# A change to a kernel

A Trainium2 kernel in Tile. Each change is traced through the code before it is run; then its result is given, and at the end why.

## The inputs

From the reference program:

~~~python
D_MODEL = 1024
BATCH = 1
SEQ = 512
DEPTH = 1
DEC_BATCH = 8
DEC_SEQ = 4
PAST_LEN = 4096
PAGE_SIZE = 128
D_CONV = D_MODEL
CONV_W = 31
HEAD_N = 64
N_HEADS = D_MODEL // HEAD_N
D_R = N_HEADS * HEAD_N
R_DECAY = 64
R_ICLR = 64
R_GATE = 128
N_SHIFT = 3 * D_R + R_DECAY + R_ICLR + R_GATE
N_IN = 2 * D_CONV + N_SHIFT + 2 * D_MODEL
D_FF = 4 * D_MODEL
RMS_EPS = 1e-6
LN_EPS = 1e-5
GN_EPS = 64e-5
kernel_name = "conformer_rwkv7_gated_hybrid_step"
_drawn_inputs = setup_inputs
def setup_inputs(seed: int = 0) -> dict:
    key = jax.random.key(seed)
    ks = jax.random.split(key, 40)
    f32 = jnp.float32
    nrm = lambda i, shape, s: (jax.random.normal(ks[i], shape, f32) * s)
    gain = lambda i, shape: 1.0 + nrm(i, shape, 0.05)
    L = DEPTH
    return {
        "x_prompt": nrm(0, (BATCH, SEQ, D_MODEL), 1.0),
        "x_sample": nrm(1, (DEC_BATCH, DEC_SEQ, D_MODEL), 1.0),
        "state_conv": nrm(2, (L, DEC_BATCH, CONV_W - 1, D_CONV), 0.5),
        "state_shift": nrm(3, (L, DEC_BATCH, D_MODEL), 1.0),
        "state_wkv": nrm(4, (L, DEC_BATCH, N_HEADS, HEAD_N, HEAD_N), 1.0),
        "pre_mix_g": gain(5, (L, D_MODEL)),
        "post_mix_g": gain(6, (L, D_MODEL)),
        "pre_ffn_g": gain(7, (L, D_MODEL)),
        "post_ffn_g": gain(8, (L, D_MODEL)),
        "w_in": nrm(9, (L, D_MODEL, N_IN), D_MODEL ** -0.5),
        "conv_w": nrm(10, (L, CONV_W, D_CONV), CONV_W ** -0.5),
        "conv_b": nrm(11, (L, D_CONV), 0.02),
        "conv_ln_g": gain(12, (L, D_CONV)),
        "conv_ln_b": nrm(13, (L, D_CONV), 0.02),
        "w_conv_out": nrm(14, (L, D_CONV, D_MODEL), D_CONV ** -0.5),
        "shift_mu": jax.random.uniform(ks[15], (L, N_SHIFT), f32),
        "decay_base": -1.0 + nrm(16, (L, D_R), 0.5),
        "w_decay_up": nrm(17, (L, R_DECAY, D_R), 0.1),
        "iclr_base": nrm(18, (L, D_R), 0.1),
        "w_iclr_up": nrm(19, (L, R_ICLR, D_R), 0.1),
        "w_gate_up": nrm(20, (L, R_GATE, D_R), R_GATE ** -0.5),
        "k_k": 0.85 + nrm(21, (L, N_HEADS, HEAD_N), 0.05),
        "k_a": gain(22, (L, N_HEADS, HEAD_N)),
        "r_k": nrm(23, (L, N_HEADS, HEAD_N), 0.1),
        "lnx_g": gain(24, (L, D_R)),
        "lnx_b": nrm(25, (L, D_R), 0.02),
        "w_rwkv_out": nrm(26, (L, D_R, D_MODEL), D_R ** -0.5),
        "w_out": nrm(27, (L, D_MODEL, D_MODEL), D_MODEL ** -0.5),
        "w_ff_up": nrm(28, (L, D_MODEL, D_FF), D_MODEL ** -0.5),
        "w_ff_down": nrm(29, (L, D_FF, D_MODEL), D_FF ** -0.5),
    }
def setup_inputs(seed=0):
    import zlib
    import numpy as np
    out = dict(_drawn_inputs(seed))
    spreads = {}
    factors = {'conv_ln_b': 4.848, 'k_k': 4.028, 'lnx_b': 5.97}
    for name, (base, spread) in spreads.items():
        noise = np.random.default_rng([zlib.crc32(name.encode()), seed]).standard_normal(out[name].shape)
        drawn = base * np.exp(spread * noise) if base else spread * noise
        out[name] = __import__('jax').numpy.asarray(drawn.astype(out[name].dtype))
    for name, factor in factors.items():
        out[name] = (out[name] * factor).astype(out[name].dtype)
    return out
~~~

## The kernel

This version passes the check below. Parts that the changes do not touch are left out, as marked.

~~~python
import math
from contextlib import ExitStack, nullcontext
import concourse.bass as bass
import concourse.tile as tile
from concourse import mybir
from concourse._compat import with_exitstack
F32 = mybir.dt.float32
F32R = mybir.dt.float32r
AF = mybir.ActivationFunctionType
ALU = mybir.AluOpType
MULT, ADD, SUB = ALU.mult, ALU.add, ALU.subtract
D = 1024
KT = 8
T = 512
NB = 8
TS = 4
N2 = T + NB * TS
N1 = N2 + NB
NPAIR = 8
C = 64
NC = T // C
CW = 31
EXT = CW - 1 + T + NB * (CW - 1 + TS)
SEG = CW - 1 + TS
RMS_EPS, LN_EPS, GN_EPS, KK_EPS = 1e-6, 1e-5, 64e-5, 1e-24
CDEC = math.exp(-0.5)
NFP, NFIRST, NPG, UB = 44, 6, 2, 2
CP, HP, HN = 300, 900, 130
LOOK, PUMP, WB, WL, WR = 1, 5, 2, 2, 2
PE = mybir.EngineType.PE
SEQ = "K0RWvg12 KvRWg3 KvRWg KvRWg4 KvRWg KvRWg5 KvRW6 K7RW89 abcdef".split()
SHARE = 1.0
S1 = ((0, 276), (276, 276))
S2 = ((0, 272), (272, 272))
VECS = [("pre_mix_g", 8), ("post_mix_g", 8), ("pre_ffn_g", 8), ("post_ffn_g", 8), ("conv_b", 8),
        ("conv_ln_g", 8), ("conv_ln_b", 8), ("decay_base", 8), ("iclr_base", 8), ("k_k", 8),
        ("k_a", 8), ("r_k", 8), ("lnx_g", 8), ("lnx_b", 8), ("shift_mu", 26)]
VOFF = {}
# ... lines 39 to 42 left out
NV = _o
CONSTS = [("ident", 128), ("mask", 128), ("maskS", 64), ("maskK", 128), ("maskB", 64), ("blk1", 128), ("cent", 128), ("blkm", 128),
          ("avg", 128), ("bmask", 8), ("eye", 256), ("scan", N2)]
COFF = {}
# ... lines 47 to 50 left out
NCONST = _o
@with_exitstack
def hybrid_step(ctx: ExitStack, tc: tile.TileContext, xT, hist, s0, win, wco, wro, wo, wup, wdn, lora,
                vecs, convw, cst, yo, convo, shifto, wkvp, wkvs):
    nc = tc.nc
    PSUM = bass.MemoryType.PSUM
# ... lines 57 to 59 left out
    def st2(out, in0, in1, op):
        stt(out=out, in0=in0, scalar=1.0, in1=in1, op0=MULT, op1=op)
    cp = ctx.enter_context(tc.tile_pool(name="cp", bufs=1))
    pg = ctx.enter_context(tc.tile_pool(name="pg", bufs=16))
    cg = ctx.enter_context(tc.tile_pool(name="cg", bufs=8))
    cv = ctx.enter_context(tc.tile_pool(name="cv", bufs=1))
    wp = ctx.enter_context(tc.tile_pool(name="wp", bufs=WB))
    pl = ctx.enter_context(tc.tile_pool(name="pl", bufs=3, space=PSUM))
    dr = ctx.enter_context(tc.tile_pool(name="dr", bufs=1, space=bass.MemoryType.DRAM))
    vt = cp.tile([128, NV], F32, name="vt")
    nc.scalar.dma_start(vt, vecs)
    cs = cp.tile([128, NCONST], F32, name="cs")
    cw = cp.tile([128, KT, CW], F32, name="cw")
    omu = cp.tile([128, 26], F32, name="omu")
    ts(omu, vt[:, VOFF["shift_mu"]:VOFF["shift_mu"] + 26], -1.0, 1.0, MULT, ADD)
    oka = cp.tile([128, 8], F32, name="oka")
    ts(oka, vt[:, VOFF["k_a"]:VOFF["k_a"] + 8], -1.0, 1.0, MULT, ADD)
    epst = cp.tile([128, 6], F32, name="epst")
    for i, e in enumerate((RMS_EPS, LN_EPS, GN_EPS, -KK_EPS, KK_EPS * 2.0 ** 20, 10 * math.log(2.0))):
        nc.vector.memset(epst[:, i:i + 1], e)
    rms_eps, ln_eps, gn_eps, kk_neg, kk_eps, kk_log = (epst[:, i:i + 1] for i in range(6))
    def vec(name, j):
        o = VOFF[name] + j
        return vt[:, o:o + 1]
    nvt = cp.tile([128, NV], F32, name="nvt")
    ts(nvt, vt, -1.0, None, MULT)
    def nvec(name, j):
        o = VOFF[name] + j
        return nvt[:, o:o + 1]
    def rsqrt(rs, x, eps, t):
        tact(LNEXP, rs, x, AF.Ln, bias=eps)
        tact(LNEXP, rs, rs, AF.Exp, scale=-0.5)
        act(t, rs, AF.Square, scale=math.sqrt(0.5))
        stt(out=t, in0=x, scalar=eps, in1=t, op0=ADD, op1=MULT)
        stt(out=rs, in0=t, scalar=1.5, in1=rs, op0=SUB, op1=MULT)
    def con(name):
        o = COFF[name]
        return cs[:, o:o + dict(CONSTS)[name]]
    ident, mask, maskS = con("ident"), con("mask"), con("maskS")
    def wload(src, paged=None, lower=nc.vector):
        raw = wp.tile([128, KT * 128], F32, name="raw", tag="raw", bufs=WR)
        nc.sync.dma_start(raw, src.rearrange("p k c -> p (k c)"))
        if paged is None:
            parts = [(wp.tile([128, KT * 128], F32R, name="whi", tag="whi"),
                      wp.tile([128, KT * 128], F32R, name="wlo", tag="wlo", bufs=WL))]
        else:
            parts = [tuple(paged.tile([128, N2], F32R, name=n, tag="pg") for n in ("wh", "wl")) for _ in range(2)]
        n = KT // len(parts)
        out = []
        for i, (hi, lo) in enumerate(parts):
            r = raw[:, i * n * 128:(i + 1) * n * 128]
            hi, lo = hi[:, 0:n * 128], lo[:, 0:n * 128]
# ... lines 112 to 115 left out
    def part_steps(w, xs, s, o, m, evac, pool, tag):
        n = len(w)
        ps = pool.tile([128, 512], F32, name=tag, tag=tag)[:, 0:m]
        for k in range(n):
            (whi, wlo), (xhi, xlo) = w[k], xs[k]
            for i, (a, b) in enumerate(((whi, xhi), (whi, xlo), (wlo, xhi))):
                nc.tensor.matmul(ps, a, b[:, o:o + m], start=k == 0 and i == 0, stop=k == n - 1 and i == 2)
            if k == n - 1:
                evac(s, ps, o, m)
            yield 0.375, 0.0
    def part_mm(*args):
        for _ in part_steps(*args):
            pass
    def linear(w, xs, split, evac, pool=pl, tag="lin"):
        for s, (o, m) in enumerate(split):
            part_mm(w, xs, s, o, m, evac, pool, tag)
    def f32sum(lhsT, x, split, evac, pool, tag):
        for s, (o, m) in enumerate(split):
            ps = pool.tile([128, 512], F32, name=tag, tag=tag)[:, 0:m]
            nc.tensor.matmul(ps, lhsT, x[:, o:o + m], start=True, stop=True)
            evac(s, ps, o, m)
    def split_hl(hi, lo, src):
        nc.scalar.copy(hi, src)
        tt(out=lo, in0=src, in1=hi.bitcast(F32), op=SUB)
    def pair_hl(pool, tag="pg", tagl=None):
        n = N1 if pool is pg else N2
        return (pool.tile([128, n], F32R, name="xh", tag=tag), pool.tile([128, n], F32R, name="xl", tag=tagl or tag))
    def hilo(src, n, pool, tag="pg", tagl=None):
        hi, lo = pair_hl(pool, tag, tagl)
        split_hl(hi[:, 0:n], lo[:, 0:n], src)
        return hi, lo
    order = [40, 41, 8, 0, 9]
    nxt = dict(g=10, v=1)
    for p, spec in enumerate(SEQ):
        for b in spec:
            if b in nxt:
                order.append(nxt[b])
                nxt[b] += 1
            elif b in "KRW":
                order.append(dict(K=24, R=16, W=32)[b] + p)
            else:
                order.append(50 + int(b, 16) if int(b, 16) < KT else 34 + int(b, 16))
    ready = []
    def win_steps(i, split, evac):
        n = len(done)
        assert order[n] == i
        while len(ready) < min(n + LOOK + 1, len(order)):
            ready.append(wload(win[order[len(ready)]], lower=nc.gpsimd))
        done.append(i)
        for s, (o, m) in enumerate(split):
            yield from part_steps(ready[n], h, s, o, m, evac, pl, "lin")
        pump(PUMP)
    def win_linear(*args):
        for _ in win_steps(*args):
            pass
    done = []
    lastact, tset = [None], [None]
    def tables(name):
        if tset[0] != name:
            with tc.issue_after(ins(lastact[0])) if lastact[0] is not None else nullcontext():
                lastact[0] = nc.scalar.preload_act_table_set(name)
            tset[0] = name
        return tc.issue_after(ins(lastact[0]))
    def tact(name, *args, **kw):
        with tables(name):
            lastact[0] = act(*args, **kw)
        return lastact[0]
    SIG, LN, EXP, LNEXP = "sigmoid_and_others", "natural_log", "exp_and_others", "natural_log_exp_and_others"
    h = [pair_hl(pg) for _ in range(KT)]
    with tc.tile_pool(name="p0", bufs=1) as p0, tc.tile_pool(name="q0", bufs=1, space=PSUM) as q0:
        start = tables(LNEXP)
        x = p0.tile([128, KT, N1], F32, name="x")
        for o, m in S1:
            for k in range(0, KT, 2):
                nc.sync.dma_start(x[:, k:k + 2, o:o + m], xT[:, k:k + 2, o:o + m])
            ready.append(wload(win[order[len(ready)]]))
        avg = p0.tile([128, 128], F32, name="avg")
        nc.vector.memset(avg, 1.0 / D)
        rs, rt = (p0.tile([128, N1], F32, name=n) for n in ("rs", "rt"))
        hfs = [p0.tile([128, N1], F32, name=f"hf{k}") for k in range(KT)]
        with start:
            for s, (o, m) in enumerate(S1):
                q = slice(o, o + m)
                ps = q0.tile([128, 512], F32, name=f"ss{s}")
                for k in range(KT):
                    sq = p0.tile([128, 276], F32, name="sq", bufs=4)
                    act(sq, x[:, k, q], AF.Square)
                    nc.tensor.matmul(ps[:, 0:m], avg, sq, start=k == 0, stop=k == KT - 1)
                rsqrt(rs[:, q], ps[:, 0:m], rms_eps, rt[:, q])
            nc.sync.dma_start(cs, cst)
            nc.sync.dma_start(cw, convw)
            for s, (o, m) in enumerate(S1):
                q = slice(o, o + m)
                for k in range(KT):
# ... lines 210 to 216 left out
    o_dr = dr.tile([KT, 128, N2], F32, name="o_dr")
    g_dr = dr.tile([2 * KT, 128, N2], F32, name="g_dr")
    def sv(t):
        return t[:, T:N2].rearrange("p (b t) -> p b t", t=TS)
    cts, convs = [], []
    def conv(j, u):
        c = cg.tile([128, N2], F32, name="c", tag="cg")
# ... lines 224 to 229 left out
        for b in range(0, NB, 4):
            u0 = u[:, CW - 1 + T + b * SEG:EXT]
            win_ = bass.AP(tensor=u0.tensor, offset=u0.offset, ap=[u0.ap[0], [SEG, 4], [1, TS], [1, CW]])
            cx = cv.tile([128, 4, TS, CW], F32, name="cx")
# ... lines 234 to 238 left out
    def pump(n):
        for _ in range(n):
            with tc.high_priority(offset=-CP):
                while convs and next(convs[0][1], None) is None:
                    convs.pop(0)
    def gate(j):
        i = 50 + j if j < KT else 34 + j
        g = cv.tile([128, N2], F32, name="g", tag="g")
        yield from win_steps(i, S2, lambda s, ps, o, m: nc.scalar.copy(g[:, o:o + m], ps))
        nc.sync.dma_start(g_dr[j], g[:, 0:N2])
    with ExitStack() as c1:
        P = lambda name, bufs: c1.enter_context(tc.tile_pool(name=name, bufs=bufs))
        p1 = P("p1", 1)
        p2 = P("p2", 2)
        qb = c1.enter_context(tc.tile_pool(name="qb", bufs=1, space=PSUM))
        qc = c1.enter_context(tc.tile_pool(name="qc", bufs=1, space=PSUM))
        page = lambda tag, pool=p1, dt=F32: pool.tile([128, N2], dt, name=tag, tag=tag)
        aux, ytx = dict(pool=qc, tag="aux"), dict(pool=qc, tag="yt")
        D64 = p1.tile([128, NC, 64], F32, name="D64")
        MT = p1.tile([128, NC, 2, 64], F32, name="MT")
        up = [p1.tile([128, 2, 128], F32R, name=f"up{n}") for n in "hl"]
        for z in (D64, MT, *(t.bitcast(F32) for t in up)):
            nc.gpsimd.memset(z, 0.0)
        maskD = p1.tile([128, 2, 2, 64], F32, name="maskD")
        nc.gpsimd.memset(maskD, 0.0)
        maskP = p1.tile([128, 2, 64], F32, name="maskP")
        nc.gpsimd.memset(maskP, 0.0)
        first16 = p1.tile([128, 1], F32, name="first16")
# ... lines 267 to 275 left out
        zar = p1.tile([128, NB, 16], F32, name="zar")
        nc.gpsimd.memset(zar, 0.0)
        zbk = p1.tile([128, 2, 64], F32, name="zbk")
        nc.gpsimd.memset(zbk, 0.0)
        vpad = p1.tile([128, 2, 64], F32, name="vpad")
        nc.gpsimd.memset(vpad, 0.0)
        def mixer(j, dst):
            nc.vector.memset(dst[:, 0:1], 0.0)
            mu, om = vec("shift_mu", j), omu[:, j:j + 1]
            def evac(s, ps, o, m):
                if s == 0:
                    act(dst[:, 1:m + 1], ps, AF.Copy, scale=mu)
                    stt(out=dst[:, 0:m], in0=ps, scalar=om, in1=dst[:, 0:m], op0=MULT, op1=ADD)
                else:
                    n = T - o
                    pv = ps[:, n:n + NB * TS].rearrange("p (b t) -> p b t", t=TS)
                    act(dst[:, o + 1:T], ps[:, 0:n - 1], AF.Copy, scale=mu)
                    act(sv(dst)[:, :, 1:TS], pv[:, :, 0:TS - 1], AF.Copy, scale=mu)
                    act(sv(dst)[:, :, 0], ps[:, n + NB * TS:m], AF.Copy, scale=mu)
                    stt(out=dst[:, o:N2], in0=ps[:, 0:N2 - o], scalar=om, in1=dst[:, o:N2], op0=MULT, op1=ADD)
            return evac
        ldf, lgf = page("t0", cv), page("t1", cv)
        evs = mixer(24, ldf), mixer(25, lgf)
        for i, (o, m) in enumerate(S1):
            for w, evac in zip(ready, evs):
                part_mm(w, h, i, o, m, evac, pl, "lin")
        done += order[:2]
        tact(SIG, ldf[0:64, 0:N2], ldf[0:64, 0:N2], AF.Tanh)
        ld = hilo(ldf[:, 0:N2], N2, p1, "ldh", "ldl")
        tact(SIG, lgf[:, 0:N2], lgf[:, 0:N2], AF.Sigmoid)
        lg = hilo(lgf[:, 0:N2], N2, p1, "lgh", "lgl")
        glu = dict(g=0, v=0)
        def glu_sig():
            if "fresh" in glu:
                j, sg = glu.pop("fresh")
                tact(SIG, sg[:, 0:N2], sg[:, 0:N2], AF.Sigmoid)
                seen.add(("sig", j))
        def glu_gate(j):
            sg = page("gsg", cv)
            glu["fresh"], glu["sg"] = (j, sg), sg
            yield from win_steps(8 + j, S2, lambda s, ps, o, m: nc.scalar.copy(sg[:, o:o + m], ps))
        def glu_val(j, sg):
            while convs and convs[0][0] <= j - UB:
                pump(1)
            u = cv.tile([128, EXT], F32, name="u", bufs=UB)
            nc.gpsimd.memset(u[:, 0:CW - 1], 0.0)
            useg = u[:, CW - 1 + T:EXT]
            nc.sync.dma_start(useg, hist[:, j, :])
            def evac(s, ps, o, m):
                n = min(m, T - o)
                tt(out=u[:, CW - 1 + o:CW - 1 + o + n], in0=ps[:, 0:n], in1=sg[:, o:o + n], op=MULT)
                if s:
                    tt(out=useg.rearrange("p (b f) -> p b f", f=SEG)[:, :, CW - 1:SEG],
                       in0=ps[:, n:m].rearrange("p (b t) -> p b t", t=TS), in1=sv(sg), op=MULT)
            yield from win_steps(j, S2, evac)
            nc.sync.dma_start(convo[j], u[:, T:EXT])
            convs.append((j, conv(j, u)))
        ch3 = lambda t: t[:, 0:T].rearrange("p (c t) -> p c t", c=NC)
        H = (slice(0, 64), slice(64, 128))
        pgs, fs, ys, seen = {}, {}, {}, set()
        def sum_steps(lhsT, x, evac, pool, tag):
            for s, (o, m) in enumerate(S2):
                ps = pool.tile([128, 512], F32, name=tag, tag=tag)[:, 0:m]
                nc.tensor.matmul(ps, lhsT, x[:, o:o + m], start=True, stop=True)
                evac(s, ps, o, m)
                yield 0.46, 0.0
        def front(p):
            glu_sig()
            lraw = page("k2")[:, 0:256]
            nc.sync.dma_start(lraw, lora[p])
            for i in range(2):
                split_hl(up[0][H[i], i, :], up[1][H[i], i, :], lraw[H[i], 0:128])
            lhi = p2.tile([128, 128], F32R, name="lhi")
            llo = p2.tile([128, 128], F32R, name="llo")
            split_hl(lhi, llo, lraw[:, 128:256])
            ap_ = p1.tile([128, 2 * N2], F32, name="ap", tag="ap")
            sg, a, pin = page("sg"), ap_[:, 0:N2], ap_[:, N2:2 * N2]
            for i, (d, b) in enumerate(((sg, "decay_base"), (a, "iclr_base"))):
                for s, (o, m) in enumerate(S2):
                    yield from part_steps([(up[0][:, i], up[1][:, i])], [ld], s, o, m,
                                          lambda s, ps, o, m: tact(SIG, d[:, o:o + m], ps, AF.Sigmoid, bias=vec(b, p)),
                                          qc, "aux")
            nc.vector.tensor_tensor_scan(sg[:, 0:N2], con("scan"), sg[:, 0:N2], 0.0, MULT, ADD)
            ep = p1.tile([128, NC * (C + 1) + 40], F32, name="ep")
            e0 = NC * (C + 1)
# ... lines 361 to 364 left out
            yield ("K", p)
            k = pgs["k"]
            k2 = page("k2")
            act(k2[:, 0:N2], k[:, 0:N2], AF.Square, scale=vec("k_k", p))
            yield 0.0, 1.2
            rs = page("rs")
            yield from sum_steps(con("blk1"), k2, lambda s, ps, o, m: act(rs[:, o:o + m], ps, AF.Relu, bias=kk_neg), **aux)
            tact(LN, rs[:, 0:N2], rs[:, 0:N2], AF.Ln, scale=2.0 ** 20, bias=kk_eps)
            tact(EXP, rs[:, 0:N2], rs[:, 0:N2], AF.Exp, scale=-0.5, bias=kk_log)
            tact(EXP, pin[:, 0:N2], sg[:, 0:N2], AF.Exp, scale=CDEC)
            tact(EXP, epp[:, :, 1:C + 1], ch3(sg), AF.Exp, scale=-CDEC)
            tact(EXP, eps[:, :, 1:TS + 1], sv(sg), AF.Exp, scale=-CDEC)
            seen.add(("exp", p))
            kk = page("kk")
            stt(out=kk[:, 0:N2], in0=k[:, 0:N2], scalar=vec("k_k", p), in1=rs[:, 0:N2], op0=MULT, op1=MULT)
            kp = page("k2")
            act(kp[:, 0:N2], a[:, 0:N2], AF.Identity, scale=vec("k_a", p), bias=oka[:, p:p + 1])
            st2(kp[:, 0:N2], k[:, 0:N2], kp[:, 0:N2], MULT)
            st2(a[:, 0:N2], a[:, 0:N2], pin[:, 0:N2], MULT)
            if p:
                yield ("tok", p - 1)
            BK = p1.tile([128, NC, 2, 64], F32, name="BK")
            LR = p2.tile([128, NC, 2, 2, 64], F32, name="LR")
            mul2 = (lambda out, in0, in1: st2(out, in0, in1, MULT),
                    lambda out, in0, in1: nc.gpsimd.tensor_tensor(out=out, in0=in0, in1=in1, op=MULT))
            for i, mul in enumerate(mul2):
                q, z = H[i], H[1 - i]
                nc.gpsimd.memset(LR[z, :, :, i, :], 0.0)
                mul(BK[q, :, i, :], ch3(kk)[q], ch3(a)[q])
                mul(BK[q, :, 1 - i, :], ch3(kp)[q], ch3(pin)[q])
                mul(LR[q, :, 0, i, :], ch3(kk)[q], epp[q, :, 0:C])
            yield 0.0, 5.0
            yield ("R", p)
            r = pgs["r"]
            for i, mul in enumerate(mul2):
                q = H[i]
                mul(LR[q, :, 1, i, :], ch3(r)[q], epp[q, :, 1:C + 1])
            rk = k
            stt(out=rk[:, 0:N2], in0=r[:, 0:N2], scalar=vec("r_k", p), in1=kp[:, 0:N2], op0=MULT, op1=MULT)
            yield 0.0, 3.0
            NQ = p2.tile([128, NC, 2, 2, 64], F32, name="NQ")
            nd = p1.tile([128, NC, 32], F32, name="nd")
            for g in range(2):
                c4 = slice(4 * g, 4 * g + 4)
                ps = qb.tile([128, 4, 2, 2, 64], F32, name="pb", tag="pb")
                for c in range(4):
                    nc.tensor.matmul(ps[:, c], BK[:, 4 * g + c], LR[:, 4 * g + c], start=True, stop=True)
                    if c < 3:
                        yield 0.43, 0.0
                for w in range(4):
                    q = slice(32 * w, 32 * w + 32)
                    nc.scalar.copy(nd[q, c4], ps[q, :, 0, w // 2, 32 * (w % 2):32 * (w % 2) + 32])
                tt(out=NQ[:, c4], in0=ps, in1=maskD.unsqueeze(1).to_broadcast([128, 4, 2, 2, 64]), op=MULT)
                for i in range(2):
                    z = H[1 - i]
                    tt(out=LR[z, c4, :, i, :], in0=ps[z, :, :, i, :], op=MULT,
                       in1=mask[z].rearrange("p (a t) -> p a t", a=2).unsqueeze(1).to_broadcast([64, 4, 2, 64]))
                yield 0.43, 3.0
            pc = p2.tile([128, NC], F32, name="pc")
            nc.scalar.copy(pc, epp[:, :, C])
            ar = p1.tile([128, 2, 32], F32, name="ar")
            a3 = ar.rearrange("p a (b t) -> p a b t", t=TS)
            st2(a3[:, 0], sv(kk), eps[:, :, 0:TS], MULT)
            st2(a3[:, 1], sv(r), eps[:, :, 1:TS + 1], MULT)
            for i in range(2):
                q = H[i]
                nc.scalar.copy(zar[q, :, 8 * i:8 * i + 8].rearrange("p b (a t) -> p a b t", a=2), a3[q])
                for e, (m0, m1) in enumerate(((kk, a), (kp, pin))):
                    nc.gpsimd.tensor_tensor(out=zbk[q, i, 32 * e:32 * e + 32], in0=m0[q, T:N2], in1=m1[q, T:N2],
                                            op=MULT)
            epS = p1.tile([128, NB], F32, name="epS")
            nc.scalar.copy(epS, eps[:, :, TS])
            f = fs[p] = dict(LR=LR, NQ=NQ, BK=BK, pc=pc, lhi=lhi, llo=llo, ar=ar, epS=epS)
            ys[p] = p2.tile([128, N2], F32, name="y")
            seen.add(("front", p))
            yield from inverse(p, NQ, nd)
        def value(p):
            f, v, rk = fs[p], pgs["v"], pgs["k"]
            bon = f["bon"] = p2.tile([128, N2], F32, name="bon")
            yield from sum_steps(con("blk1"), rk, lambda s, ps, o, m: tt(out=bon[:, o:o + m], in0=ps,
                                                                       in1=v[:, 64 + o:64 + o + m], op=MULT), **aux)
            seen.add(("bon", p))
            nc.scalar.copy(vpad[:, :, 32:64], v[:, 64 + T:64 + N2].unsqueeze(1).to_broadcast([128, 2, 32]))
        def inverse(p, NQ, nd):
            nt = p1.tile([128, 2 * N2], F32, name="nt", tag="ap")[:, 0:1024].rearrange("p (s t) -> p s t", s=32)
            nc.vector.transpose(nt.rearrange("p s t -> p t s"),
                                nd.rearrange("p c t -> p t c").unsqueeze(3).to_broadcast([128, 32, NC, 4]))
            R = p1.tile([128, 8, 32], F32, name="R")
            nc.scalar.copy(R, con("eye").rearrange("p (j t) -> p j t", j=8))
            half = lambda t, d, o, n: bass.AP(tensor=t.tensor, offset=t.offset + o, ap=[t.ap[0], [d, 2], *n])
            for s in range(15):
                nj, n = s // 4 + 1, 15 - s
                tmp = p1.tile([128, 64], F32, name="rt")
                tv = tmp[:, 0:2 * nj * n].rearrange("p (a j t) -> p a j t", a=2, j=nj)
                rv = half(R, 144, s + 1, [[32, nj], [1, n]])
                tt(out=tv, in0=half(R, 144, s, [[32, nj], [0, n]]),
                   in1=half(nt, 528, 33 * s + 1, [[0, nj], [1, n]]), op=MULT)
                tt(out=rv, in0=rv, in1=tv, op=SUB)
            td = p1.tile([128, NC, 32], F32, name="td", tag="nd")
            nc.vector.transpose(td.rearrange("p c (j g) -> p j c g", g=4), R.rearrange("p j t -> p (j t)"))
            rd = p1.tile([128, NC, 32], F32, name="rd", tag="R")
            nc.vector.transpose(rd.rearrange("p c t -> p (c t)"), td.rearrange("p c t -> p (c t)"))
            sq3 = lambda tag: page(tag)[:, 0:T].rearrange("p (c t) -> p c t", c=NC)
            DT64 = sq3("rs")
            nc.gpsimd.memset(DT64, 0.0)
            for dst, src, copy in ((DT64, td, nc.scalar.copy), (D64, rd, nc.gpsimd.tensor_copy)):
                for w in range(4):
                    q, o = slice(32 * w, 32 * w + 32), 32 * (w % 2)
                    copy(dst[q, :, o:o + 32], src[q])
            yield 0.0, 15.0
            def product(lhsT, rhs, out):
                ps = qb.tile([128, NC, 64], F32, name="pb", tag="pb")
                for c in range(NC):
                    nc.tensor.matmul(ps[:, c, :], lhsT(c), rhs[:, c, :], start=True, stop=True)
                    if c % 2 and c < NC - 1:
                        yield 0.43, 0.0
                out(ps)
                yield 0.43, 1.5
            def to_m(ps):
                for i in range(2):
                    nc.scalar.copy(MT[H[i], :, i, :], ps[H[i]])
            yield from product(lambda c: NQ[:, c, 0], DT64, to_m)
            x = D64
            for it in range(3):
                def to_x(ps):
                    if it < 2:
                        tt(out=xn, in0=D64, in1=ps, op=SUB)
                    else:
                        for i in range(2):
                            tt(out=NQ[H[i], :, 0, i, :], in0=D64[H[i]], in1=ps[H[i]], op=SUB)
                xn = sq3(("kk", "k2")[it]) if it < 2 else None
                yield from product(lambda c: MT[:, c], x, to_x)
                x = xn
            seen.add(("inv", p))
        def tokens(p):
            BK, v = fs[p]["BK"], pgs["v"]
            BKt = p1.tile([128, NC, 128], F32, name="BKt")
            for g in range(2):
                ps = qc.tile([128, 4, 128], F32, name="ch", tag="ch")
# ... lines 504 to 507 left out
            SV = p1.tile([128, NC + 1, 2, 64], F32, name="SV")
            for g in range(3):
                ps = qc.tile([128, 4, 128], F32, name="ch", tag="ch")
# ... lines 511 to 521 left out
        def chain(p, BKt, SV):
            f, y = fs[p], ys[p]
            LR, NQ, pc = f["LR"], f["NQ"], f["pc"]
            B = (slice(0, 64), slice(64, 128))
            for c in range(NC):
                if c % 4 == 0:
                    yt = qc.tile([128, 4, 128], F32, name="yt", tag="yt")
                ch = qc.tile([128, 4, 128], F32, name="ch", tag="ch")
                xs = p1.tile([128, 128], F32, name="xs")
                sP = p1.tile([128, 128], F32, name="sP")
# ... lines 532 to 555 left out
        def sample(p):
            f, y = fs[p], ys[p]
            ps = qc.tile([128, 512], F32, name="aux", tag="aux")
            zb = zbk.rearrange("p a b -> p (a b)")
            nc.tensor.matmul(ps[:, 0:64], zb, f["ar"].rearrange("p a b -> p (a b)"), start=True, stop=True)
            nc.tensor.transpose(ps[:, 128:256], zb, ident)
            nc.tensor.transpose(ps[:, 256:384], vpad.rearrange("p a b -> p (a b)"), ident)
            sm = p1.tile([128, 2, 64], F32, name="sm")
            tt(out=sm, in0=ps[:, 0:64].unsqueeze(1).to_broadcast([128, 2, 64]), in1=maskP, op=MULT)
            smk = p1.tile([128, 2, 64], F32, name="smk")
            tt(out=smk, in0=ps[:, 0:64].unsqueeze(1).to_broadcast([128, 2, 64]),
               in1=con("maskK").rearrange("p (a t) -> p a t", a=2), op=MULT)
            smb = p1.tile([128, 2, 32], F32, name="smb")
            tt(out=smb, in0=ps[:, 32:64].unsqueeze(1).to_broadcast([128, 2, 32]),
               in1=con("maskB").rearrange("p (a t) -> p a t", a=2), op=MULT)
            zbt = p1.tile([128, 128], F32, name="zbt")
            nc.scalar.copy(zbt, ps[:, 128:256])
            uv = p1.tile([128, 128], F32, name="uv")
            nc.gpsimd.memset(uv, 0.0)
            nc.scalar.copy(uv[32:64, 0:64], ps[32:64, 256:320])
            nc.scalar.copy(uv[96:128, 0:64], ps[96:128, 320:384])
            sx = p1.tile([128, NB + 1, 64], F32, name="st")
            nc.gpsimd.memset(sx[:, NB, :], 0.0)
            st = sx[:, 0:NB, :]
            nc.sync.dma_start(st, s0[p])
            yield 0.43, 1.2
            xy = qc.tile([128, 512], F32, name="aux", tag="aux")
            xv = xy[:, 0:128].rearrange("p (g b t) -> p g b t", g=4, b=NB)
            nc.tensor.matmul(xy[:, 0:128], uv, smk.rearrange("p a t -> p (a t)"), start=True, stop=False,
                             skip_group_check=True)
            for b in range(NB):
                nc.tensor.matmul(xv[:, :, b, :], sx[:, b:b + 2, :], zar[:, b, :], start=False, stop=b == NB - 1,
                                 skip_group_check=True)
                if b in (1, 3, 5):
                    yield 0.43, 0.0
            xc = p1.tile([128, 128], F32, name="xc")
# ... lines 592 to 594 left out
            nx = p1.tile([128, 64], F32, name="nx")
# ... lines 596 to 598 left out
            for it in range(TS - 1):
                nc.tensor.matmul(xy[:, 256:320], sm, z, start=True, stop=True)
                if it < TS - 2:
                    zn = p2.tile([128, 64], F32, name="zn")
                    tt(out=zn, in0=nx, in1=xy[:, 256:320], op=SUB)
                    z = zn
                else:
                    for i in range(2):
                        q = slice(64 * i, 64 * i + 32)
                        tt(out=uv[q, 0:64], in0=nx[q, :], in1=xy[q, 256:320], op=SUB)
                yield 0.22, 0.8
            nc.tensor.matmul(xy[:, 320:384], uv, smb.rearrange("p a t -> p (a t)"), start=True, stop=True)
            for i in range(2):
                tt(out=y[H[i], T:N2], in0=xy[0:64, 320 + 32 * i:352 + 32 * i],
                   in1=xc[0:64, 64 * i + 32:64 * i + 64], op=ADD)
            ux = cv.tile([128, NB, 64], F32, name="cx")
            nc.gpsimd.tensor_tensor(out=ux, in0=uv[:, 0:64].unsqueeze(1).to_broadcast([128, NB, 64]),
                                    in1=con("bmask").unsqueeze(2).to_broadcast([128, NB, 64]), op=MULT)
            yield 0.22, 3.0
            ps = qc.tile([128, NB, 64], F32, name="aux", tag="aux")
            nc.tensor.matmul(ps.rearrange("p b v -> p (b v)"), zbt, ux.rearrange("p b v -> p (b v)"),
                             start=True, stop=True)
            tt(out=st, in0=ps, in1=st, op=ADD)
            nc.gpsimd.tensor_tensor(out=st, in0=st, in1=f["epS"].unsqueeze(2).to_broadcast([128, NB, 64]), op=MULT)
            nc.sync.dma_start(wkvs[p], st)
            seen.add(("smp", p))
            yield 0.87, 0.0
        def groupnorm(p):
            f, y = fs[p], ys[p]
            yc, sq = page("t0", cv), page("t1", cv)
            def cevac(s, ps, o, m):
                act(sq[:, o:o + m], ps, AF.Square)
                nc.scalar.copy(yc[:, o:o + m], ps)
            yield from sum_steps(con("cent"), y, cevac, **ytx)
            yield 0.0, 1.0
            rs = page("t2", cv)
            yield from sum_steps(con("blkm"), sq,
                                 lambda s, ps, o, m: tact(LNEXP, rs[:, o:o + m], ps, AF.Ln, bias=gn_eps), **ytx)
            tact(LNEXP, rs[:, 0:N2], rs[:, 0:N2], AF.Exp, scale=-0.5)
            o = yc[:, 0:N2]
            st2(o, o, rs[:, 0:N2], MULT)
            act(o, o, AF.Identity, scale=vec("lnx_g", p), bias=vec("lnx_b", p))
            st2(o, o, f["bon"], ADD)
            for s, (oo, m) in enumerate(S2):
                yield from part_steps([(f["lhi"], f["llo"])], [lg], s, oo, m,
                                      lambda s, ps, oo, m: tt(out=yc[:, oo:oo + m], in0=ps, in1=yc[:, oo:oo + m], op=MULT),
                                      qc, "yt")
            nc.sync.dma_start(o_dr[p], o)
        def fronts():
            for p in range(NPAIR):
                if p:
                    yield ("smp", p - 1)
                yield from front(p)
        def samples():
            for p in range(NPAIR):
                yield ("front", p)
                yield ("W", p)
                yield from value(p)
                yield from sample(p)
        def chains():
            for p in range(NPAIR):
                yield ("front", p)
                yield ("W", p)
                BKt, SV = yield from tokens(p)
                yield ("inv", p)
                yield from chain(p, BKt, SV)
                yield ("bon", p)
                yield from groupnorm(p)
        def linears():
            for p, spec in enumerate(SEQ):
                for b in spec:
                    if b == "K":
                        if p:
                            yield ("bon", p - 1)
                        pgs["k"] = page("k")
                        yield from win_steps(24 + p, S1, mixer(8 + p, pgs["k"]))
                        seen.add(("K", p))
                    elif b == "R":
                        yield ("exp", p)
                        pgs["r"] = page("sg")
                        yield from win_steps(16 + p, S1, mixer(p, pgs["r"]))
                        seen.add(("R", p))
                    elif b == "W":
                        if p:
                            yield ("tok", p - 1)
                            yield ("smp", p - 1)
                        v = pgs["v"] = p1.tile([128, 128 + T], F32, name="v")
                        nc.gpsimd.memset(v[:, 0:64], 0.0)
                        nc.gpsimd.memset(v[:, 64 + N2:128 + T], 0.0)
                        yield from win_steps(32 + p, S1, mixer(16 + p, v[:, 64:64 + N2]))
                        seen.add(("W", p))
                    elif b == "g":
                        yield from glu_gate(glu["g"])
                        glu["g"] += 1
                    elif b == "v":
                        yield ("sig", glu["v"])
                        yield from glu_val(glu["v"], glu["sg"])
                        glu["v"] += 1
                    else:
                        yield from gate(int(b, 16))
        def merge(streams, filler):
            t, owed = 0.0, 0.0
            at, need = {}, {}
            def advance(g):
                while True:
                    try:
                        x = next(g)
                    except StopIteration:
                        at.pop(g), need.pop(g)
                        return 0.0
                    if isinstance(x[0], str):
                        need[g] = x
                        if x not in seen:
                            return 0.0
                    else:
                        need[g] = None
                        at[g] = t + x[0] + x[1]
                        return x[0]
            free = lambda g: g in at and (need[g] is None or need[g] in seen)
            for g in (*streams, filler):
                at[g], need[g] = 0.0, None
            while at:
                fill = free(filler)
                pick = [g for g in streams if free(g) and at[g] <= t and not (fill and owed > 0)]
                if pick:
                    c = advance(pick[0])
                    owed += SHARE * c
                elif fill:
                    c = advance(filler)
                    owed = max(owed - c, 0.0)
                else:
                    t = min(at[g] for g in streams if free(g))
                    continue
                t += c
        for _ in glu_gate(0):
            pass
        glu_sig()
        for _ in glu_val(0, glu["sg"]):
            pass
        for _ in glu_gate(1):
            pass
        glu.update(g=2, v=1)
        with tc.manual_schedule(engines={PE}):
            merge([chains(), samples(), fronts()], linears())
    c2 = ctx.enter_context(ExitStack())
    fp = c2.enter_context(tc.tile_pool(name="fp", bufs=NFP))
    ql = c2.enter_context(tc.tile_pool(name="ql", bufs=2, space=PSUM))
    page = lambda name: fp.tile([128, N2], F32, name=name, tag="pg")
    keep = lambda name, tag: fp.tile([128, N2], F32, name=name, tag=tag, bufs=1)
    lc = [0]
    def temp(name):
        lc[0] += 1
        return cv.tile([128, N2], F32, name=name, tag=("t0", "t1", "t2")[lc[0] % 3])
    aux = dict(pool=ql, tag="aux")
    ALL = slice(0, N2)
    HALF = tuple(slice(o, o + m) for o, m in S2)
    def acc_sq(acc, j, src, q, first=None):
        if first or first is None and j == 0:
            act(acc[:, q], src[:, q], AF.Square)
        else:
            sq = temp("sq")
            act(sq[:, q], src[:, q], AF.Square)
            tt(out=acc[:, q], in0=acc[:, q], in1=sq[:, q], op=ADD)
    def rstd(rs, acc, eps, s):
        t = temp("rt")
        f32sum(con("avg"), acc, S2[s:s + 1],
               lambda _, ps, o, m: rsqrt(rs[:, o:o + m], ps, eps, t[:, o:o + m]), **aux)
    def rstd_sum(rs, src, eps, s):
        o, m = S2[s]
        ps = ql.tile([128, 512], F32, name="aux", tag="aux")[:, 0:m]
        for j in range(KT):
            sq = temp("sq")
            act(sq[:, 0:m], src[j][:, o:o + m], AF.Square)
            nc.tensor.matmul(ps, con("avg"), sq[:, 0:m], start=j == 0, stop=j == KT - 1)
        t = temp("rt")
        rsqrt(rs[:, o:o + m], ps, eps, t[:, o:o + m])
    def gate_in(j, g):
        nc.sync.dma_start(g[:, ALL], g_dr[j])
        tact(SIG, g[:, ALL], g[:, ALL], AF.Sigmoid)
        return g
    ohl = []
    for j in range(KT):
        o = page("o")
        nc.sync.dma_start(o[:, ALL], o_dr[j])
        ohl.append(hilo(o[:, ALL], N2, fp))
    ms = []
    for j in range(KT):
        g = gate_in(j, page("g"))
        linear(wload(wro[j]), ohl, S2,
               lambda s, ps, o, m: tt(out=g[:, o:o + m], in0=ps, in1=g[:, o:o + m], op=MULT))
        ms.append(g)
    pump(300)
    with tc.high_priority(offset=HP):
# ... lines 792 to 812 left out
        def evac(s, ps, o, m):
            q = slice(o, o + m)
            tt(out=g[:, q], in0=ps, in1=g[:, q], op=MULT)
            tt(out=g[:, q], in0=g[:, q], in1=ms[j][:, q], op=ADD)
            split_hl(hl[0][:, q], hl[1][:, q], g[:, q])
        linear(wload(wco[j]), chl, S2, evac)
        mhl.append(hl)
    x1 = [cg.tile([128, N2], F32, name="m", tag="cg") for _ in range(KT)]
    ws = [wload(wo[j], fp if j < KT - 1 else None) for j in range(KT)]
    def x_half(s):
        out = []
        for j in range(0, KT, 2):
            t = page("xt")
            for i, (o, m) in enumerate(S2):
                nc.sync.dma_start(t[:, o:o + m], xT[:, j + i, HALF[s]])
                out.append(t[:, o:o + m])
        return out
    xs = [x_half(0), None]
    acc, xacc, rs, rs2 = (keep(n, n) for n in ("acc", "xacc", "rs", "rs2"))
    h2 = mhl
    def w_out(s, order):
        q = HALF[s]
        for j in order:
            part_mm(ws[j], mhl, s, *S2[s], lambda s, ps, o, m: nc.scalar.copy(x1[j][:, q], ps), pl, "lin")
            acc_sq(acc, j, x1[j], q, j == order[0])
# ... lines 838 to 854 left out
    def up_evac(hi, lo):
        def evac(s, ps, o, m):
            q = slice(o, o + m)
            t = cv.tile([128, EXT], F32, name="ff", tag="u", bufs=UB)
            act(t[:, q], ps, AF.Relu)
            act(hi[:, q], t[:, q], AF.Square)
            act(t[:, q], t[:, q], AF.Square)
            tt(out=lo[:, q], in0=t[:, q], in1=hi[:, q].bitcast(F32), op=SUB)
        return evac
# ... lines 864 to 875 left out
    with tc.high_priority(offset=HN):
# ... lines 877 to 880 left out
    def down(j):
        f = part[j]
        def evac(s, ps, o, m):
            q = slice(o, o + m)
            tt(out=f[:, q], in0=ps, in1=f[:, q], op=ADD)
            acc_sq(acc, j, f, q)
        return evac
    for half in range(2):
# ... lines 889 to 896 left out
        for j in range(KT if half == 0 else KT - 2):
            w = wload(wdn[j, 2 * half]) + wload(wdn[j, 2 * half + 1])
            if half == 0:
                f = cv.tile([128, N2], F32, name="f", tag=("gsg", "g")[j]) if j < 2 else \
# ... lines 901 to 916 left out
def _consts(np):
    s, t = np.arange(64)[:, None], np.arange(64)[None, :]
    strict, incl = (s < t).astype(np.float32), (s <= t).astype(np.float32)
    mask = np.tile(np.concatenate([strict, incl], 1), (2, 1))
    s, t = np.arange(32)[:, None], np.arange(32)[None, :]
    same = s // TS == t // TS
    maskS = np.tile(np.concatenate([same & (s < t), same & (s <= t)], 1).astype(np.float32), (4, 1))
# ... lines 924 to 932 left out
    bmask = np.tile(np.kron(np.eye(NB), np.ones((TS, 1))), (4, 1))
# ... lines 934 to 941 left out
def kernel(**inputs):
# ... lines 943 to 945 left out
    I = {k: np.asarray(v) for k, v in inputs.items()}
    def blocks(w):
        kk, n = w.shape
        return w.reshape(kk // 128, 128, n // 128, 128).transpose(2, 1, 0, 3)
# ... lines 950 to 955 left out
    up = np.concatenate([I["w_decay_up"][0], I["w_iclr_up"][0]], 0).reshape(128, NPAIR, 128)
    lora = np.concatenate([up, I["w_gate_up"][0].reshape(128, NPAIR, 128)], 2).transpose(1, 0, 2)
# ... lines 958 to 968 left out
    args = [nc.dram_tensor(k, a.shape, mybir.dt.from_np(a.dtype), kind="ExternalInput").ap()
            for k, a in arrays.items()]
    args += [nc.dram_tensor(k, s, F32, kind="ExternalOutput").ap() for k, s in outs.items()]
# ... lines 972 to 974 left out
    tok = lambda a: np.moveaxis(np.asarray(a), (1, 0), (-2, -1)).reshape(a.shape[2:] + (D,))
    y = tok(res["yo"])
    cv = tok(res["convo"].transpose(1, 0, 2))
# ... lines 978 to 985 left out
~~~

## The check

Each version is built for the chip and then run in the instruction-level simulator with its race detector on. The run must end, and the outputs must be finite and agree with the reference within bounds. A version can fail by a data race, a semaphore race, a deadlock, NaN or inf, wrong values, a read of memory that it has not written, or a refusal by the build. The simulator fills memory that was never written with NaN and refuses most reads of bytes that still belong to an earlier tile. Tile gives a tile its slot at its first write; tiles of one tag take their slots in the order in which the code first writes them, while other ready work may be reordered; a deadlock over slots is found when the kernel is built.

## Change 1, to the kernel above

~~~diff
--- before.py
+++ after.py
@@ -28,8 +28,8 @@
 CP, HP, HN = 300, 900, 130
 LOOK, PUMP, WB, WL, WR = 1, 5, 2, 2, 2
 PE = mybir.EngineType.PE
-SEQ = "K0RWvg12 KvRWg3 KvRWg KvRWg4 KvRWg KvRWg5 KvRW6 K7RW89 abcdef".split()
-SHARE = 1.0
+SEQ = "K0RWv1gK2" "RWvg3K" "RWvg4K" "RWvg5K" "RWvg6K" "RWvg7K" "RWv8K" "RW9ab" "cdef"
+SHARE = 0.4
 S1 = ((0, 276), (276, 276))
 S2 = ((0, 272), (272, 272))
 VECS = [("pre_mix_g", 8), ("post_mix_g", 8), ("pre_ffn_g", 8), ("post_ffn_g", 8), ("conv_b", 8),
@@ -145,16 +145,13 @@
         split_hl(hi[:, 0:n], lo[:, 0:n], src)
         return hi, lo
     order = [40, 41, 8, 0, 9]
-    nxt = dict(g=10, v=1)
-    for p, spec in enumerate(SEQ):
-        for b in spec:
-            if b in nxt:
-                order.append(nxt[b])
-                nxt[b] += 1
-            elif b in "KRW":
-                order.append(dict(K=24, R=16, W=32)[b] + p)
-            else:
-                order.append(50 + int(b, 16) if int(b, 16) < KT else 34 + int(b, 16))
+    nxt = dict(g=10, v=1, K=24, R=16, W=32)
+    for b in SEQ:
+        if b in nxt:
+            order.append(nxt[b])
+            nxt[b] += 1
+        else:
+            order.append(50 + int(b, 16) if int(b, 16) < KT else 34 + int(b, 16))
     ready = []
     def win_steps(i, split, evac):
         n = len(done)
@@ -665,37 +662,38 @@
                 yield ("bon", p)
                 yield from groupnorm(p)
         def linears():
-            for p, spec in enumerate(SEQ):
-                for b in spec:
-                    if b == "K":
-                        if p:
-                            yield ("bon", p - 1)
-                        pgs["k"] = page("k")
-                        yield from win_steps(24 + p, S1, mixer(8 + p, pgs["k"]))
-                        seen.add(("K", p))
-                    elif b == "R":
-                        yield ("exp", p)
-                        pgs["r"] = page("sg")
-                        yield from win_steps(16 + p, S1, mixer(p, pgs["r"]))
-                        seen.add(("R", p))
-                    elif b == "W":
-                        if p:
-                            yield ("tok", p - 1)
-                            yield ("smp", p - 1)
-                        v = pgs["v"] = p1.tile([128, 128 + T], F32, name="v")
-                        nc.gpsimd.memset(v[:, 0:64], 0.0)
-                        nc.gpsimd.memset(v[:, 64 + N2:128 + T], 0.0)
-                        yield from win_steps(32 + p, S1, mixer(16 + p, v[:, 64:64 + N2]))
-                        seen.add(("W", p))
-                    elif b == "g":
-                        yield from glu_gate(glu["g"])
-                        glu["g"] += 1
-                    elif b == "v":
-                        yield ("sig", glu["v"])
-                        yield from glu_val(glu["v"], glu["sg"])
-                        glu["v"] += 1
-                    else:
-                        yield from gate(int(b, 16))
+            n = dict(K=0, R=0, W=0)
+            for b in SEQ:
+                p = n.get(b)
+                if b == "K":
+                    if p:
+                        yield ("bon", p - 1)
+                    pgs["k"] = page("k")
+                    yield from win_steps(24 + p, S1, mixer(8 + p, pgs["k"]))
+                elif b == "R":
+                    yield ("exp", p)
+                    pgs["r"] = page("sg")
+                    yield from win_steps(16 + p, S1, mixer(p, pgs["r"]))
+                elif b == "W":
+                    if p:
+                        yield ("tok", p - 1)
+                        yield ("smp", p - 1)
+                    v = pgs["v"] = p1.tile([128, 128 + T], F32, name="v")
+                    nc.gpsimd.memset(v[:, 0:64], 0.0)
+                    nc.gpsimd.memset(v[:, 64 + N2:128 + T], 0.0)
+                    yield from win_steps(32 + p, S1, mixer(16 + p, v[:, 64:64 + N2]))
+                elif b == "g":
+                    yield from glu_gate(glu["g"])
+                    glu["g"] += 1
+                elif b == "v":
+                    yield ("sig", glu["v"])
+                    yield from glu_val(glu["v"], glu["sg"])
+                    glu["v"] += 1
+                else:
+                    yield from gate(int(b, 16))
+                if p is not None:
+                    seen.add((b, p))
+                    n[b] += 1
         def merge(streams, filler):
             t, owed = 0.0, 0.0
             at, need = {}, {}
@@ -739,7 +737,7 @@
             pass
         glu.update(g=2, v=1)
         with tc.manual_schedule(engines={PE}):
-            merge([chains(), samples(), fronts()], linears())
+            merge([fronts(), chains(), samples()], linears())
     c2 = ctx.enter_context(ExitStack())
     fp = c2.enter_context(tc.tile_pool(name="fp", bufs=NFP))
     ql = c2.enter_context(tc.tile_pool(name="ql", bufs=2, space=PSUM))
~~~

### Trace

1. The diff, hunk by hunk.
 - Constants: `SEQ` becomes one flat string and `SHARE` goes from 1.0 to 0.4.
 - `order`: `nxt` now counts K, R and W too. This drives `wload` indices and the raw/whi/wlo slots.
 - `linears`: a counter `n` gives the pair index, and `seen.add((b, p))` moves to the end of the loop. Touched pages are k, sg, v, gsg, g and u.
 - `merge` call: `fronts()` now comes before `chains()` and `samples()`. This alters PE order, and with it the users of tags aux, yt, ch, pb, lin and the p1/p2 slots.

2. Does the string hold every block once? It spells K0RWv1gK2, RWvg3K, RWvg4K, RWvg5K, RWvg6K, RWvg7K, RWv8K, RW9ab, cdef. K: 1+1+5+1 = 8. R and W: 1+5+1+1 = 8. v: 1+5+1 = 7, so v1 to v7. g: 1+5 = 6, so g2 to g7. Digits 0 to f appear once each. All 16 gates, 8 pairs and the remaining glu blocks are present.

3. Does `assert order[n] == i` hold? The prefix is 40, 41, 8, 0, 9. Then K gives 24, `0` gives 50, R 16, W 32, v 1, `1` 51, g 10, K 25, `2` 52. `linears` calls `win_steps(24)`, gate 50, 16, 32, `glu_val(1)`, 51, `glu_gate(2)` with 8+2 = 10, then 25. The last f is 49 on both sides. Hex letters a to f are no keys of `nxt` or `n`. The indices agree on every trip.

4. Can `merge` run out of free generators? R(p) waits for exp p, which needs K(p). K(p) comes at the end of the previous group and waits for bon p-1. That needs W(p-1), already emitted. W(p) waits for tok and smp p-1, which do not need W(p). v(p+1) waits for sig p+1, set at the start of front(p), or at front(p+1) if missed. Front(p+1) needs smp p, hence W(p), which precedes v(p+1). No ring appears; v7 after W6 fits the same rule.

5. `glu_gate` sets `glu["fresh"]` before its matmuls and yields between them. Could `glu_sig` from a starting front apply the sigmoid to a half-written sg? First trip: front(0) consumes fresh for gate 1, completed before merge. With SHARE 0.4 a 0.43 stream step owes 0.172 and one 0.375 filler step pays it. K0 ends near t = 7.5, R0 near 20.4, W0 near 28.1. `seen.add(("front", 0))` falls near 35.5, with v1 at its 15th of 16 steps (omitted lines may shift this slightly).

6. Next, `inverse(0)` yields 15.0, during which tokens and sample take about 6 units of PE time. That leaves some 22 filler steps: v1 ends, gate 1 ends, g2 reaches about step 5. Then four products of four steps bring at least 16 filler steps plus four latencies of 1.5. g2 needs only 11 more. So front(1) starts with g2 finished and its evac traced. K1 or a later block is then in progress.

7. Middle trip. From R(p) seen to the end of g(p+2), the filler has 48 steps: W, v, g. Front(p) still has 8 NQ steps and 16 product steps, each followed by a filler step, plus latencies 3+6+15+6 = 30. With chain steps near 0.43 filling these, the filler still makes about 37 more steps, so about 61 against 48. The margin is positive but rests on omitted chain costs. In the last trip there is no g after g7, which precedes K6.

8. Tag aux has one slot and sample holds `xy` across yields. Could a front matmul on PE's fixed order come between? Front(p+1) waits on `yield ("smp", p - 1)` in `fronts`, and `seen.add(("smp", p))` follows the last aux use. During sample(p), front(p) is only in `inverse`, which uses pb. `value` is in the same generator. Closed. yt and ch belong to the chains generator alone.

9. Does priority for fronts overwrite a live SBUF tile? BK, LR, NQ, pc and y are allocated after `yield ("tok", p - 1)`. Since tokens(p-1) comes after chain(p-2) and groupnorm(p-2), two slots suffice for LR, NQ, pc and y; BK, with one slot, is last read in tokens(p-1). k is guarded by `bon`, r's page sg by `exp`, v by `tok` and `smp`. zar, zbk, ar and epS are rewritten only after smp. Pages kk, k2, rs and ap in `inverse` are used by the same generator as the next front.

10. Exceptions are lhi and llo: two slots, written at the start of front(p+1), before its tok wait. groupnorm(p-1) reads the older pair. If the front ran ahead to its blk1 sum first, k2 would wait for lraw, lraw for the lhi copy, that for groupnorm's matmul, and this would sit later in PE order: a ring. Does the schedule do so?

11. chain(p-1) becomes free at inv p-1, just before front(p) starts. The blk1 sum of front(p+1) comes a full front later: aux steps 3, latencies 1.2+5+3+6+15+6, 24 matmul steps with filler about 19, and the wait for R; more than 60 units. Eight chunks plus groupnorm must fit. The chunk's yields are among the omitted lines, so this cannot be closed exactly; printed costs of 0.2 to 0.9 per step suggest that it fits. The printed lines show no overrun.

12. gsg and u: g(j+1) follows v(j) in the string, so the one gsg slot is free of later reads. `while convs and convs[0][0] <= j - UB` still drains conv(j-2) before u(j). Gate pages g are written, stored by DMA and released in turn. The pump total from `win_steps` is unchanged, as every `win_steps` still pumps once.

13. Are values altered? `mixer(8+p)`, `mixer(p)` and `mixer(16+p)` take p from the counter before it increments, and `n[b] += 1` follows. The flag (K, p) is set after the final evac. Activation tables follow trace order through `tables`. The manual PE order is the trace order, so producers precede consumers. No operand, shape or engine changes.

14. Weighing: no certain fault appears. The riskiest access is the lhi write in front(p+1) against groupnorm(p-1), closed only by timing until `yield ("tok", p - 1)`. Next is the sigmoid on a gate in progress, which the count in steps 5 to 7 keeps clear. The forecast is a pass, with deadlock as the main alternative.

Verdict before the run: it passes the check (chance of passing: 70 in 100).

### Result

The version deadlocked.

~~~text
DeadlockException: Deadlock detected!
Tile v_4347 (needed by I-4350, InstMemset from kernel.py::280) is waiting for a slot of tag 'v' (without tag= or offset=, a tile's tag is its name) of pool 'p1' (bufs=1); all of that tag's slots are held by v_3477.
Tile ep_5069 (needed by I-5070, InstMemset from kernel.py::360) is waiting for a slot of tag 'ep' (without tag= or offset=, a tile's tag is its name) of pool 'p1' (bufs=1); all of that tag's slots are held by ep_4189.
Tile k_4895 (needed by I-4896, InstMemset from kernel.py::280) is waiting for a slot of tag 'k' (without tag= or offset=, a tile's tag is its name) of pool 'p1' (bufs=1); all of that tag's slots are held by k_4022.
Tile LR_5245 (needed by I-5246, InstMemset from kernel.py::389) is waiting for a slot of tag 'LR' (without tag= or offset=, a tile's tag is its name) of pool 'p2' (bufs=2); all of that tag's slots are held by LR_3456, LR_4365.
Tile uv_5610 (needed by I-5611, InstMemset from kernel.py::571) is waiting for a slot of tag 'uv' (without tag= or offset=, a tile's tag is its name) of pool 'p1' (bufs=1); all of that tag's slots are held by uv_4730.
Tile lhi_4162 (needed by I-4164, InstTensorCopy from kernel.py::138) is waiting for a slot of tag 'lhi' (without tag= or offset=, a tile's tag is its name) of pool 'p2' (bufs=2); all of that tag's slots are held by lhi_2438, lhi_3252.
Tile k2_4192 (needed by I-4193, InstActivation from kernel.py::365) is waiting for a slot of tag 'k2' (without tag= or offset=, a tile's tag is its name) of pool 'p1' (bufs=1); all of that tag's slots are held by k2_4156.
Tile whi_4353 (needed by I-4355, InstTensorCopy from kernel.py::112) is waiting for a slot of tag 'whi' (without tag= or offset=, a tile's tag is its name) of pool 'wp' (bufs=2); all of that tag's slots are held by whi_4026, whi_4235.
[cut]
~~~

## Trying a fix

Step 10 found this ring: `lhi_4162` needs a slot, both held by `lhi_2438` and `lhi_3252`; behind it `k2_4192` waits for `k2_4156`, the `lraw` page. Putting `fronts()` first exposed it. A flag set after `groupnorm(p)` must gate `front(p + 2)`, covering `llo` without more SBUF.

~~~diff
--- before.py
+++ after.py
@@ -646,4 +646,6 @@
                 if p:
                     yield ("smp", p - 1)
+                if p > 1:
+                    yield ("gn", p - 2)
                 yield from front(p)
         def samples():
@@ -662,4 +664,5 @@
                 yield ("bon", p)
                 yield from groupnorm(p)
+                seen.add(("gn", p))
         def linears():
             n = dict(K=0, R=0, W=0)
~~~

Every read of the older `lhi` and `llo` is now emitted before `front(p)` rewrites their slots, so no earlier PE work needs a later release. `groupnorm(p - 2)` depends only on older pairs, so the guard adds no ring in `merge`, and no memory is added. A later front gives the pending gate more time before its sigmoid. The omitted chain and conv lines could still hide a second slot ring, but a pass is likelier. Chance of passing: 86 in 100.

The patched version passed the check.

The run confirms that no slot ring is left and that the values agree; the patched version was not run on a chip. "must gate" is too strong: by the printed lines, the same wait placed just before the `blk1` sum would also do. "Putting `fronts()` first exposed it" is not shown by itself: change 1 also lowers `SHARE` and reorders `SEQ`, and no run separates the three. The patch cures the fault, but orders slightly more than it needs: all of `front(p)` waits for groupnorm p-2, though its decay and iclr matmuls do not read `lhi` or `llo`.

## Why change 1 failed

The deciding rule comes from the code and the message: a slot must not depend for its release on a PE instruction queued behind one that needs the slot. `manual_schedule(engines={PE})` fixes PE in traced order. In the passing kernel `chains()` came first with `SHARE` 1.0 and another `SEQ`, and groupnorm stayed ahead by schedule only. The messages do not print the order of PE, and the yields of `chain` are left out; that groupnorm's read of the older `lhi` stood behind the next front's `blk1` sum follows from the slots that the messages show as held, and from the patch, which changes that order and removes the deadlock.

On a chip. The build stops while the instructions are being ordered, so no program exists and nothing reaches a chip.

The trace in hindsight. Step 11 dismissed the ring of step 10: "printed costs of 0.2 to 0.9 per step suggest that it fits". An estimate of time stood in for an ordering event, and the printed events show that none exists. front(p+1) needs smp p and K(p+1), which needs bon p; both come from `samples()`. Through W(p), smp p also needs tok p-1, but `tokens(p-1)` follows only groupnorm(p-2), one pair too early. The front's own wait on `chains()`, `yield ("tok", p - 1)`, is reached in front(p+1) after the `blk1` sum. There it names tok p, which follows groupnorm(p-1), so it would be sufficient but comes too late. The line that sets `tok` is left out; it is taken here to stand in `tokens`.

Step 11 also left out that `pick[0]` now serves fronts before chains whenever both are free and due and the filler does not take the step. Step 9 was right for `LR`, whose allocation follows the guard.

The second suspicion, the sigmoid on an unfinished gate, has the same lines in the patched version, which passed. The pass shows that the gate was clear in the patched schedule, not that an event guards it.

To carry over. When generators that fix PE order are reprioritised, check for each tile written in one and last read in another that the last PE instruction that the slot's release needs is traced before the first matmul that depends on that slot. An awaited event, direct or through other events, guarantees this; a margin in estimated step costs does not.
